# A change to a kernel

A Trainium2 kernel in raw Bass. Each change is traced through the code before it is run; then its result is given, and at the end why.

## The inputs

From the reference program:

~~~python
D_MODEL = 1024
BATCH = 1
SEQ = 2048
DEPTH = 2
DEC_BATCH = 8
DEC_SEQ = 1
PAST_LEN = 4096
PAGE_SIZE = 128
HEAD_DIM = 64
GROUP_W = D_MODEL // 4
CONV_W = GROUP_W
CONV_K = 3
RWKV_W = GROUP_W
RWKV_HEADS = RWKV_W // HEAD_DIM
LORA_W = 64
LORA_A = 64
RWKV_SHIFT_W = 3 * RWKV_W + LORA_W + LORA_A
MLA_HEADS = GROUP_W // HEAD_DIM
Q_RANK = 256
KV_RANK = 128
NOPE_DIM = 64
ROPE_DIM = 32
V_DIM = HEAD_DIM
MLA_W = MLA_HEADS * V_DIM
N_MEM = 256
MEM_HEADS = 4
MEM_W = MEM_HEADS * HEAD_DIM
D_MIX = CONV_W + RWKV_W + MLA_W + MEM_W
IN_SPLITS = (CONV_W, CONV_W, CONV_W, CONV_W, RWKV_SHIFT_W, RWKV_W, Q_RANK, KV_RANK, ROPE_DIM, MLA_W, MEM_W, MEM_W)
D_IN = 4 * CONV_W + RWKV_SHIFT_W + RWKV_W + Q_RANK + KV_RANK + ROPE_DIM + MLA_W + 2 * MEM_W
RWKV_SPLITS = (RWKV_W, RWKV_W, RWKV_W, LORA_W, LORA_A)
Q_BLOCK = 128
RMS_EPS = 1e-6
LNX_EPS = 64e-5
ROPE_BASE = 10000.0
DECAY_SCALE = 0.6065306597
MLA_SCALE = (NOPE_DIM + ROPE_DIM) ** -0.5
NEG_INF = -1e30
~~~

The reference program's inputs, by name, type and shape:

~~~text
x_prompt: float32 [1, 2048, 1024]
x_sample: float32 [8, 1, 1024]
cache_ckv: float32 [2, 320, 128, 128]
cache_krope: float32 [2, 320, 128, 32]
cache_mem_k: float32 [2, 8, 256, 4, 64]
cache_mem_v: float32 [2, 8, 256, 4, 64]
state_conv: float32 [2, 8, 2, 256]
state_rwkv_shift: float32 [2, 8, 896]
state_rwkv: float32 [2, 8, 4, 64, 64]
page_table: int32 [8, 32]
mem_prompt: float32 [1, 256, 1024]
pre_norm_g: float32 [2, 1024]
post_norm_g: float32 [2, 1024]
w_in: float32 [2, 1024, 3360]
w_out: float32 [2, 1024, 1024]
conv_w: float32 [2, 3, 256]
rwkv_mu: float32 [2, 896]
rwkv_w0: float32 [2, 256]
rwkv_w2: float32 [2, 64, 256]
rwkv_a0: float32 [2, 256]
rwkv_a2: float32 [2, 64, 256]
rwkv_k_k: float32 [2, 256]
rwkv_k_a: float32 [2, 256]
rwkv_r_k: float32 [2, 4, 64]
rwkv_lnx_g: float32 [2, 256]
rwkv_lnx_b: float32 [2, 256]
mla_q_norm_g: float32 [2, 256]
mla_w_uq: float32 [2, 256, 384]
mla_kv_norm_g: float32 [2, 128]
mla_w_uk: float32 [2, 128, 4, 64]
mla_w_uv: float32 [2, 128, 4, 64]
mem_norm_g: float32 [2, 1024]
w_mem_k: float32 [2, 1024, 256]
w_mem_v: float32 [2, 1024, 256]
~~~

## The kernel

This version passes the check below. Parts that the changes do not touch are left out, as marked.

~~~python
from contextlib import ExitStack
import concourse.bass as bass
import numpy as np
from concourse import mybir
F32 = mybir.dt.float32
BF16 = mybir.dt.bfloat16
I32 = mybir.dt.int32
ALU = mybir.AluOpType
ACT = mybir.ActivationFunctionType
AX = mybir.AxisListType.X
MULT, ADD, SUB, POW, MAX, MIN = ALU.mult, ALU.add, ALU.subtract, ALU.pow, ALU.max, ALU.min
P = 128
D = 1024
KD = D // P
L = 2
S = 2048
NS = 8
T = 256
NB = S // T
IT = NB + 1
# ... lines 21 to 33 left out
STEPS = sum((b // 2 + 1) * 8 for b in range(NB))
GROUPS = [("wlal", 1792, 128), ("k", 1280, 256), ("r", 1024, 256), ("v", 1536, 256), ("ckv", 2432, 192),
# ... lines 36 to 89 left out
def rope_tables():
    half = RD // 2
    inv = np.power(np.float32(10000.0), (-np.arange(half, dtype=np.float32) / np.float32(half)))
    pos = np.concatenate([np.arange(S), np.full(NS, PAST)]).astype(np.float32)
# ... lines 94 to 96 left out
class Block:
    def __init__(self, l, block, m=None, e=None):
        self.m, self.e = m, e
        self.l, self.block, self.prompt = l, block, block is not None
        self.px = l * IT + block + 1 if self.prompt else l * IT
        self.ot = l * IT + (block if self.prompt else NB)
        if self.prompt:
            self.it, self.ip, self.tok, self.n, self.tiles = l * NB + block, l * NB + block, block * T, T, 2
        else:
            self.n, self.tiles = NS, 1
        self.ns = NS if block == 0 else 0
        self.unit = l * NS + block - 1 if block else None
        self.steps = 0
        self.turns = self.prompt and block + 1 < NB
        self.last = self.prompt and block + 1 == NB
        self.bank = 0 if self.last else 4
        self.fast = bool(block)
        self.fp = l * (NB - 1) + block - 1 if self.fast else None
class Sig:
    def __init__(self, ctx, nc, name, n, base=0):
        self.h, self.n, self.base = ctx.enter_context(nc.semaphore(name)), n, base
    def at(self, it, k):
        return it * self.n + (k + self.base)
def build_program(nc, a):
    ctx = ExitStack()
    with ctx:
# ... lines 123 to 137 left out
        pr = sb("pr", [P, 7, T + 1])
# ... lines 139 to 157 left out
        xin = sb("xin", [P, 2, D])
        st = sb("st", [P, 48]); xsum = sb("xsum", [P, 16])
# ... lines 160 to 191 left out
        xn = swaa[:, :, :].rearrange("p a t -> p (a t)")
# ... lines 193 to 201 left out
        mst = [[st[:, 16 + 4 * i:20 + 4 * i] for i in range(4)], [mm4[:, i, :] for i in range(4)]]
# ... lines 203 to 211 left out
        psum, rsum, rinv = ml[:, 48:80].rearrange("p (r k) -> p r k", k=4), ml[:, 80:88], ml[:, 88:96]
        inv64 = T3[:, :, :].rearrange("p a (b d) -> p (a b) d", d=64)
        whole = lambda t: t[:, :, :].rearrange("p a (b q) -> p a b q", b=2)
        PTe = [[whole(t) for t in (T1, T2, T3, eP)],
               [pr[:, 2 * i:2 * i + 2, 1:1 + T].rearrange("p a (b q) -> p a b q", b=2) for i in range(3)] + [whole(Ls)]]
        junk = mix[:, :, :].rearrange("p k t -> p (k t)")
        Q96f = Q96[:, :, :].rearrange("p h t -> p (h t)")
        fst = Q96f[:, 0:5 * P]
        shn = Q96f[0:NS, 0:896]
        cvn = qr[0:2 * NS, 0, :]
        memx = hT[:, :, :].rearrange("p k t -> p (k t)")[:, 0:2 * D].rearrange("p (j d) -> p j d", j=2)
        xfirst = kv[:, 4096:6144].rearrange("p (j d) -> p j d", j=2)
        memT = kv[:, 8192:10240].rearrange("p (k n) -> p k n", k=KD)
        xq = xin[:, :, :].rearrange("p j d -> p (j d)").rearrange("p (t c) -> p t c", c=256)
        winf = win[:, :, :].rearrange("p s n -> p (s n)")
        win2 = [win[:, s, 0:KD * 256].rearrange("p (k n) -> p k n", k=KD) for s in range(2)]
        win7 = [win[:, s, :].rearrange("p (m k n) -> p m k n", m=7, k=KD // 2) for s in range(2)]
        Gf = G[:, :, :, :].rearrange("p h a t -> p (h a t)")
        KRf = KR[:, :, :, :, :].rearrange("p a j k t -> p (a j k t)")
        XXf = XX[:, :, :, :].rearrange("p h a t -> p (h a t)")
        pieces = [Gf[:, 0:1024], Gf[:, 1024:2048], KRf, Sm[:, :, :].rearrange("p a k -> p (a k)")]
        krg = OO[:, :, :].rearrange("p a t -> p (a t)")
        kTs = [PT[:, 0, :, :].rearrange("p i t -> p (i t)"), PT[:, 1, :, :].rearrange("p i t -> p (i t)"),
               Bp[:, :, :].rearrange("p a t -> p (a t)"), Kt[:, :, :].rearrange("p a t -> p (a t)")]
        krT = [XXf[:, 0:512], aa[:, :, :].rearrange("p a t -> p (a t)")]
        dS, Pb = XXf[:, 512:768], XXf[:, 768:896]
        QLd = QLz[:, :].rearrange("p (c x) -> p c x", x=36)[:, :, 0:NH]
# ... lines 239 to 244 stand in the diff
        state = lambda o: kv[:, o:o + 512].rearrange("p (b j) -> p b j", j=64)
        S0, SD, SW = [state(1536), state(3584)], [state(5632), state(11264)], state(3072)
        e4 = [kv[:, 11776:12288], kv[:, 1024:1536]]
        shn2, cvn2 = [kv[0:NS, 1536:2048], kv[0:NS, 3584:3968]], kv[0:NS, 11776:12032]
        def small(o, k, rows=slice(0, P)):
            return kv[rows, 7680 + o:7680 + o + k * NS].rearrange("p (k b) -> p k b", b=NS)
        spr, sT1, sT2, sT3, ssw, saa = small(0, 7), small(56, 2), small(72, 2), small(88, 7), small(144, 2), small(160, 2)
        seP, sB, sbon, syy, ssq, sinv, sqd = (small(o, k) for o, k in ((176, 2), (192, 2), (208, 2), (224, 2), (240, 3), (264, 2), (280, 2)))
        half_rows = slice(0, RD)
        skrr, skrp = small(296, 1, half_rows)[:, 0, :], small(304, 1, half_rows)[:, 0, :]
        sQ96, sqr, stmp = small(312, 4, slice(0, NOPE)), small(344, 4, half_rows), small(376, 4, half_rows)
        scs, sge, su = small(408, 2), small(424, 8), small(488, 2)
        sown, sownr = small(88, 4), small(376, 4, half_rows)
        ssab = kv[:, 7680 + 424:7680 + 440]
        cko, krs = kv[0:NS, 5632:5760], kv[0:NS, 5760:5792]
        T1f, T2f, T3f = (t[:, :, :].rearrange("p a t -> p (a t)") for t in (T1, T2, T3))
        def K(name, n=None, m=P):
            w = dict(CONSTS)[name] if n is None else n
            return cst[0:m, COFF[name]:COFF[name] + w]
        def V(name, i=0, n=1):
            return vec[:, VOFF[name] + i:VOFF[name] + i + n]
        def mx(B):
            return mix if B.prompt else smix
        ident, bones, ones = K("ident"), K("bones"), K("ones")
        mgram = K("mgram").rearrange("p (a q) -> p a q", a=3)
        mlev = K("mlev").rearrange("p (a q) -> p a q", a=6)
        def bc(ap, shape):
# ... lines 272 to 281 left out
        s_mem = {n: sig("mem_" + n, c, int(n == "out")) for n, c in dict(ss=2, xn=2, tp=2, hT=4, kv=2, kvr=1, kt=1, out=64, pw=2, pr=2).items()}
# ... lines 283 to 289 left out
        s_xl = sig("residual_loaded", 16)
# ... lines 291 to 377 left out
        s_wou = sig("w_out_used", KD, base=1)
        s_os = sig("out_squares_summed", 1)
        s_of = sig("residual_added", 1, base=1)
        s_od = sig("residual_stored", 16, base=1)
# ... lines 382 to 408 left out
        xres, csd, wfast = a["xres"], a["cs"], a["wfast"]
# ... lines 410 to 417 left out
        def prompt_rows(l, tok):
            rows = xres[l, tok:tok + T, :] if l else a["x_prompt"][0, tok:tok + T, :]
            return rows.rearrange("(t p) d -> p t d", p=P)
        def sample_rows(l):
            return xres[l, S:S + NS, :] if l else a["x_sample"][:, 0, :]
        blk = ctx.enter_context(nc.Block())
# ... lines 424 to 441 left out
        def prompt_loop(eng, body, l):
            for m in range(NB // 2):
                for e in range(2):
                    body(Block(l, m * 2 + e, m, e), m, e)
# ... lines 446 to 468 left out
        def _(sp):
# ... lines 470 to 473 left out
            def memory_loads(l):
                sl = bass.ds(l, 1)
                sp.wait_ge(s_pj.h, s_pj.at(l * NB, 0))
# ... lines 477 to 484 left out
                if l:
                    sp.wait_ge(s_od.h, s_od.at((l - 1) * IT + 1, 0))
                sp.dma_start(xfirst, prompt_rows(l, 0)).then_inc(s_xf.h, 16)
            for l in range(L):
# ... lines 489 to 495 left out
                def load_x(px, tok):
# ... lines 497 to 499 left out
                    rows = xres[l, tok:tok + T, :] if l else a["x_prompt"][0, tok:tok + T, :]
# ... lines 501 to 503 left out
                if l == 0:
                    sp.wait_ge(s_const.h, 32)
                    sp.dma_start(xin[NS:P, 0, :], a["x_prompt"][0, 0:P - NS, :]).then_inc(s_const.h, 16)
                    sp.dma_start(xin[0:NS, 0, :], sample_rows(l)).then_inc(s_x.h, 16)
# ... lines 508 to 510 left out
                sp.wait_ge(s_od.h, s_od.at(l * IT, 0))
                for p in (0, RD, NOPE):
                    sp.dma_start(scs[p:p + RD, :, :], csd[:, :, S:S + NS].rearrange("c p t -> p c t")).then_inc(s_scs.h, 16)
# ... lines 514 to 526 left out
                def block(B):
                    rope_rows(B)
                    for g in range(2 if B.block else 0, NG):
                        if g == 3 and B.block:
                            store_rows(B.ot - 1, B.tok - T)
                        if g == 11:
# ... lines 533 to 535 left out
                            out_weights(B.ot, B.ip, 0)
                            out_weights(B.ot, B.ip, 1)
                        if g == 6 and B.turns:
                            sp.wait_ge(s_od.h, s_od.at(B.ot, 0))
# ... lines 540 to 562 left out
                def store_rows(ot, tok):
                    sp.wait_ge(s_of.h, s_of.at(ot, 1))
                    o = xres[l + 1:l + 2, bass.ds(tok, T), :].rearrange("a (t p) d -> p (a t) d", p=P)
                    sp.dma_start(o, xin[:, :, :]).then_inc(s_od.h, 16)
# ... lines 567 to 571 left out
                def in_weights(ip, g):
                    _, c0, w = GROUPS[g]
                    i = pair_of(g)
                    if ip % NB and i is not None:
                        pair_weights(ip, g, i)
                        return
                    if g < 2:
                        sp.wait_ge(s_pj.h, s_pj.at(ip - 1, LAST[NG - 2 + g] + 1) if ip % NB else s_pj.at(ip, 0))
# ... lines 580 to 582 left out
                    src = a["w_in"][sl, :, c0:c0 + w].rearrange("a (p k) n -> p (a k) n", k=KD)
                    for k0, k1 in ([(0, KD)] if c0 else [(1, KD), (0, 1)]):
                        sp.dma_start(win2[g % 2][:, k0:k1, 0:w], src[:, k0:k1, :]).then_inc(s_wi[g % 2].h, 16)
                def pair_weights(ip, g, i):
                    s, fp = g % 2, l * (NB - 1) + ip % NB - 1
# ... lines 588 to 601 left out
                def out_weights(it, ip, i):
                    last = ip % NB == NB - 1
                    if i < 2:
                        sp.wait_ge(s_wou.h, s_wou.at(it, 0))
# ... lines 606 to 609 left out
                    else:
                        sp.wait_ge(s_wou.h, s_wou.at(it, i - 3))
# ... lines 612 to 615 left out
                def prompt_block(B, m, e):
                    block(B)
                    if B.block + 1 < NB:
                        in_weights(B.ip + 1, 0)
                    for i in range(2, 4):
                        out_weights(B.ot, B.ip, i)
                    if B.block + 1 < NB:
                        in_weights(B.ip + 1, 1)
                    out_weights(B.ot, B.ip, 4)
                    out_weights(B.ot, B.ip, 5)
                    if B.block < 4:
                        out_weights(B.ot, B.ip, 6)
                        out_weights(B.ot, B.ip, 7)
                    if B.turns:
                        sp.wait_ge(s_xn.h, s_xn.at(B.px + 1, 2))
                    else:
                        sp.wait_ge(s_od.h, s_od.at(B.ot, 0))
                    sp.dma_start(xin[:, :, :], prompt_rows(l, B.tok)).then_inc(s_xl.h, 16)
                    for i in range(6 if B.block > 3 else KD, KD):
                        out_weights(B.ot, B.ip, i)
                    memory_rows(B.unit + 1 if B.block else l * NS, B.it)
                    if B.block == 0:
                        sp.wait_ge(s_mem["kvr"].h, s_mem["kvr"].at(l, 1))
                        for b in range(NS):
                            sp.dma_start(S0[b // 4][:, 2 * (b % 4):2 * (b % 4) + 2, :],
                                         a["state_rwkv"][sl, b].rearrange("a (p h) i j -> (h i) (a p) j", p=2)).then_inc(s_sl.h, 16)
                    sample_stores(B.block)
                def sample_stores(block):
                    if block == 0:
                        sp.wait_ge(s_sac.h, s_sac.at(l, SAC["queries"]))
                        sp.dma_start(a["ckv"][sl, S:S + NS, :].rearrange("a p c -> p (a c)"), cko).then_inc(s_sco.h, 16)
                        sp.dma_start(a["krope"][sl, S:S + NS, :].rearrange("a p c -> p (a c)"), krs).then_inc(s_sco.h, 16)
                    elif block == 3:
                        sp.wait_ge(s_sdv.h, s_sdv.at(l, SDV["out"]))
                        for b in range(NS):
                            sp.dma_start(a["st_s"][sl, b].rearrange("a (p h) i j -> (h i) (a p) j", p=2),
                                         SD[b // 4][:, 2 * (b % 4):2 * (b % 4) + 2, :]).then_inc(s_sts.h, 16)
                    elif block == 4:
                        sp.wait_ge(s_srr.h, s_srr.at(l, 1))
                        shift = a["shift_s"][sl].rearrange("a b c -> (a b) c")
                        sp.dma_start(shift[:, 0:512], shn2[0]).then_inc(s_sts.h, 16)
                        sp.dma_start(shift[:, 512:896], shn2[1]).then_inc(s_sts.h, 16)
                        sp.dma_start(a["conv_s"][sl, :, 1, :].rearrange("a b c -> (a b) c"), cvn2).then_inc(s_sts.h, 16)
                        sp.dma_start(a["conv_s"][sl, :, 0, :].rearrange("a b c -> (a b) c"),
                                     a["state_conv"][sl, :, 1, :].rearrange("a b c -> (a b) c")).then_inc(s_sts.h, 16)
                prompt_loop(lambda: sp, prompt_block, l)
# ... lines 662 to 667 stand in the diff
                sp.dma_start(a["conv_p"][sl].rearrange("a k c -> (a k) c"), fst[0:2, P:3 * P]).then_inc(s_state.h, 16)
# ... lines 669 to 676 stand in the diff
            sp.wait_ge(s_co.h, L * NB * s_co.n + 1)
            sp.wait_ge(s_sco.h, L * s_sco.n)
            sp.wait_ge(s_mem["out"].h, L * s_mem["out"].n + 1)
        @blk.tensor
        def _(pe):
            def mm(out, lhsT, rhs, start=True, stop=True):
                return pe.matmul(out, lhsT, rhs, start=start, stop=stop, skip_group_check=True)
            def tr(out, in_, w):
                return pe.transpose(out, in_, ident[0:w, 0:w])
            def turn_vectors(l):
                pe.wait_ge(s_lvl.h, s_lvl.at(l, s_lvl.n))
                mm(PP[7][:, 0:NVEC], vecrow[:, :], ident[0:NVEC, 0:NVEC]).then_inc(s_vt.h, 1)
            def turn_memory(l):
                for j in range(2):
                    pe.wait_ge(s_mem["xn"].h, s_mem["xn"].at(l, j + 1))
                    for dt in range(KD):
                        c = (dt % 2) * T + j * P
                        last = tr(PP[dt // 2][:, c:c + P], memx[:, j, dt * P:(dt + 1) * P], P)
                    last.then_inc(s_mem["tp"].h, 1)
            def turn_x(px, rows, j, k=1, bank=6):
                pe.wait_ge(s_xn.h, s_xn.at(px, j + k))
                for dt in range(KD):
                    last = tr(PP[bank + dt // 4][:, (dt % 4) * P:(dt % 4 + 1) * P], rows.rearrange("p (c k) -> p k c", k=KD)[:, dt, :], P)
                last.then_inc(s_xt.h, k)
            def halves(bank, n, parts=P):
                return PP[bank][0:parts, :].rearrange("p (a t) -> p a t", a=2)[:, :, 0:n]
            def tile(B, t, k0=0, k1=KD):
                g, i, c, f = TILES[t]
# ... lines 705 to 837 left out
            def lora(B):
                pe.wait_ge(s_of.h, s_of.at(B.ot, 0))
                pe.wait_ge(s_lor.h, s_lor.at(B.it, 1))
                for p in range(2):
                    for r0, bank in ((0, 4), (64, 5)):
                        last = mm(halves(bank, B.n)[:, p, :], w2a2[r0:r0 + 64, p * P:(p + 1) * P],
                                  pr[r0:r0 + 64, 6, 1:1 + B.n])
# ... lines 845 to 855 left out
            def rwkv_chunks(B):
# ... lines 857 to 863 left out
                def natural(j):
# ... lines 865 to 867 left out
                    for p in range(2):
                        for i, src in enumerate((pr[:, 4 + p, 1 + j * P:1 + (j + 1) * P], Kt[:, p, j * P:(j + 1) * P],
# ... lines 870 to 1042 left out
            def attention_out(B):
                if B.prompt:
# ... lines 1045 to 1087 left out
            def group_norm(B, part):
                if part == 0:
                    pe.wait_ge(s_yr.h, s_yr.at(B.ip, 4))
                    if B.prompt:
# ... lines 1092 to 1097 left out
            def project_out(B):
                w = min(B.n, P)
                if B.last:
                    prompt_states(B.l)
                    pe.wait_ge(s_mix.h, s_mix.at(B.ot, 1))
                pe.wait_ge(s_uvr.h, s_uvr.at(B.ip, 1))
                for i0, k in enumerate(OUT_ORDER):
                    if k == 6:
                        pe.wait_ge(s_mix.h, s_mix.at(B.ot, 1))
                    if B.prompt:
                        pe.wait_ge(s_wo[i0 % 4].h, s_wo[i0 % 4].at(B.ip, 16 * (i0 // 4 + 1)))
                    if B.prompt:
                        sample_step(B, i0)
                    wo = woutq[i0 % 4] if B.prompt and not B.last else woutd[i0]
                    if k == 2 and B.prompt:
                        pe.wait_ge(s_lvr.h, s_lvr.at(B.it, 1))
                    for j in range(B.tiles):
# ... lines 1115 to 1119 left out
                    last.then_inc(s_wou.h, 1)
                    if B.last and i0 < 7:
                        decode(B.unit + 1, i0 + 1)
            def project_sample(B, i0, halves):
# ... lines 1124 to 1129 left out
                if halves[-1] == 1:
                    last.then_inc(s_wou.h, 1)
# ... lines 1132 to 1196 left out
            def decode(n, slot):
# ... lines 1198 to 1211 left out
                def rotary(half):
                    if half == 0:
                        if b < NS - 1:
                            pe.wait_ge(s_of.h, s_of.at(n // NS * IT + b + 1, 0))
# ... lines 1216 to 1283 left out
            for l in range(L):
# ... lines 1285 to 1289 left out
                for j in range(2):
                    for k in range(KD):
                        if j == 0 and k % 2 == 0:
                            pe.wait_ge(s_mem["hT"].h, s_mem["hT"].at(l, k // 2 + 1))
                        if j == 1 and k == KD // 2:
                            turn_x(l * IT, xn, 0, 2, bank=4)
# ... lines 1296 to 1323 left out
                B = Block(l, None)
# ... lines 1325 to 1333 left out
                if l + 1 < L:
                    turn_vectors(l + 1)
                pe.wait_ge(s_mix.h, s_mix.at(B.ot, 1))
                for i0 in range(2, 6):
                    project_sample(B, i0, (0, 1))
                if l + 1 < L:
                    turn_memory(l + 1)
        @blk.vector
        def _(v):
# ... lines 1343 to 1353 left out
            def normalise_memory(l):
                for j in range(2):
                    v.wait_ge(s_mem["ss"].h, s_mem["ss"].at(l, j + 1))
                    last = v.tensor_scalar(st[:, 4 + j:5 + j], st[:, j:j + 1], 1.0 / D, EPS, MULT, ADD)
                    inverse_roots(s_mem["pw"], s_mem["pr"], last, l, j + 1)
                    v.tensor_scalar(memx[:, j, :], memx[:, j, :], st[:, 4 + j:5 + j], None, MULT).then_inc(s_mem["xn"].h, 1)
# ... lines 1360 to 1372 left out
            def turn_rows(B, k0, k1):
# ... lines 1374 to 1377 left out
                if k1 == 8:
                    last.then_inc(s_hT.h, 2)
                    drain()
                    v.tensor_copy(st[:, 47:48], st[:, 46:47]).then_inc(s_xn.h, 2)
            def token_sums(B):
                h = [[hT[:, a * 4:(a + 1) * 4, j * P:(j + 1) * P] for j in range(2)] for a in range(2)]
                v.wait_ge(s_wou.h, s_wou.at(B.ot, 6))
# ... lines 1385 to 1404 left out
            def shift(B, a0, a1, seen):
                n = B.n
                if B.fast and a1 - a0 == 2:
                    take_pair(B, seen // 2 - 1, pr[:, a0:a1, 1:1 + n])
                else:
                    seen_tiles(B, seen)
                cur = pr[:, a0:a1, 1:1 + n]
                d = T3[:, 0:a1 - a0, 0:n]
                v.tensor_copy(halo[:, a0:a1], pr[:, a0:a1, n:n + 1].rearrange("p a o -> p (a o)"))
                v.tensor_tensor(d, pr[:, a0:a1, 0:n], cur, SUB)
# ... lines 1415 to 1418 left out
                v.tensor_copy(pr[:, a0:a1, 0:1], halo[:, a0:a1].unsqueeze(2)).then_inc(s_shift.h, 1)
                drain()
            def bonus(B):
                n = B.n
                v.wait_ge(s_sqd.h, s_sqd.at(B.it, 3))
                v.tensor_tensor(bon[:, :, 0:n], halves(3, n), pr[:, 4:6, 1:1 + n], MULT).then_inc(s_bor.h, 1)
            def rwkv_prepare(B):
                it, n = B.it, B.n
                kx, rx, vx = (pr[:, i:i + 2, 1:1 + n] for i in (2, 0, 4))
# ... lines 1428 to 1621 left out
            def centre(B):
# ... lines 1623 to 1627 left out
                if B.prompt:
# ... lines 1629 to 1678 left out
                v.wait_ge(s_av.h, n0 // 2 + 3 * (m + 1) + s_av.base)
                drain()
                v.tensor_copy(inv64, scalars(rinv, 64)).then_inc(s_on.h, 1)
                return scaled
            def gate_attention(B):
                n = B.n
                v.wait_ge(s_uv.h, s_uv.at(B.ot, 1))
                if B.prompt:
                    x = mix[:, 4:6, :]
                    v.scalar_tensor_tensor(x, x, 0.5, halves(4, n), MULT, MULT)
                    drain()
                    v.tensor_tensor(x, x, halves(freed_banks(B.m)[4], n), MULT).then_inc(s_uvr.h, 1)
                    return
                for p in range(2):
                    v.scalar_tensor_tensor(smix[:, 4 + p, 0:n], smix[:, 4 + p, 0:n], 0.5, sample_values(p), MULT, MULT)
            def memory_max(B, j):
                top, neg, _, _ = mst[j]
                v.wait_ge(s_ms.h, s_ms.at(B.ip, j + 1))
                for h in range(2):
                    v.tensor_reduce(top[:, 2 * h:2 * h + 2], halves(memory_bank(B.m, j, h), T), AX, MAX)
                drain()
                v.tensor_scalar(neg, top, -MEM_SCALE, None, MULT).then_inc(s_mx.h, 1)
            def memory_norm(B, j):
                _, _, total, inv = mst[j]
                v.wait_ge(s_me.h, s_me.at(B.ip, j + 1))
                v.reciprocal(inv, total)
                drain()
                v.tensor_tensor(Pm[j], Pm[j], scalars(inv, T), MULT).then_inc(s_mn.h, 1)
# ... lines 1707 to 1720 stand in the diff
                    inverse_roots(s_pw, s_pr, last, it, (j + 1) * k, k)
                    for i in range(2):
                        q = slice(i * 512, (i + 1) * 512)
                        last = v.scalar_tensor_tensor(xn[0:w, q], PP[B.bank + 2 * j + i][r0 * i:r0 * i + w, :], r, postg[0:w, q], MULT, MULT)
# ... lines 1725 to 1731 stand in the diff
            def sample_head(B):
                l = B.l
                if B.block == 0:
                    latent_squares(B)
                elif B.block == 1:
                    sample_keys(l)
                elif B.block in (2, 3):
                    if B.block == 2:
                        v.wait_ge(s_sac.h, s_sac.at(l, SAC["decay"]))
                    spread(l, 0 if B.block == 2 else 3)
            def latent_squares(B):
                v.wait_ge(s_pa.h, s_pa.at(B.ip, NTILES))
                v.tensor_tensor(ssq[:, 0, :], sproj[:, 7, :], sproj[:, 7, :], MULT)
                v.tensor_tensor(ssq[:, 1:3, :], sproj[:, 9:11, :], sproj[:, 9:11, :], MULT).then_inc(s_sdv.h, 1)
            def sample_latents(B, scaled):
                l, n = B.l, NS
                v.tensor_copy(smq[:, :, :], sproj[:, 11:13, :])
                v.wait_ge(s_scs.h, s_scs.at(l, 112))
                v.tensor_tensor(skrp, sproj[RD:2 * RD, 8, :], scs[RD:2 * RD, 1, :], MULT)
                v.tensor_tensor(skrr, sproj[0:RD, 8, :], scs[0:RD, 0, :], MULT)
                drain()
                v.tensor_tensor(skrr, skrr, skrp, ADD)
                v.wait_ge(s_spe.h, s_spe.at(l, SPE["norms"]))
                v.tensor_scalar(sinv[:, 0, :], PP[0][:, 0:n], 1.0 / R, EPS, MULT, ADD)
                v.tensor_scalar(sinv[:, 1, :], PP[0][:, n:2 * n], 1.0 / 256, EPS, MULT, ADD).then_inc(s_sdv.h, 1)
                v.wait_ge(s_spo.h, s_spo.at(l, 1))
                v.scalar_tensor_tensor(sck[:, :], sproj[:, 7, :], V("kn"), sinv[:, 0, :], MULT, MULT)
# ... lines 1759 to 1953 left out
            def sample_memory(l):
# ... lines 1955 to 1964 left out
                v.tensor_copy(st[:, 47:48], st[:, 46:47]).then_inc(s_mix.h, 1)
            v.memset(st[:, 40:48], 0.0)
# ... lines 1967 to 1973 left out
            for l in range(L):
                if l == 0:
                    read_vectors(0)
                v.memset(pr[:, :, 0:1], 0.0)
# ... lines 1978 to 1997 left out
                v.tensor_copy(st[:, 47:48], st[:, 46:47])
                drain()
                def block(B, m, e):
# ... lines 2001 to 2019 left out
                        sample_prepare(B, scaled)
                    elif B.block == 2:
                        sample_states(B, (0, 1, 2), {1: (0, 4), 2: (4, 8)})
                    elif B.block == 3:
                        sample_states(B, (3, 4), {4: (0, 8)})
                    elif B.block == 4:
                        sample_finish(l)
                    elif B.last:
                        v.wait_ge(s_fp.h, s_fp.at(l, 1))
                        v.tensor_copy(fst[0:7, 0:P], PP[6][0:7, 0:P])
                        v.tensor_copy(fst[0:2, P:3 * P], PP[6][0:2, P:3 * P])
                        v.tensor_copy(fst[0:HD, 3 * P:5 * P], PP[7][0:HD, 0:2 * P]).then_inc(s_fpr.h, 1)
                        decode_operands(B.unit + 1)
                        decode_memory_scores(B.unit + 1)
                        decode_max(B.unit + 1)
                        decode_shift(B.unit + 1)
                    if B.block < 5:
                        drain()
                        v.tensor_copy(st[:, 47:48], st[:, 46:47]).then_inc(s_sbk.h, 1)
                    if B.turns:
                        token_sums(B)
                    if not B.last:
                        residual(B)
                prompt_loop(lambda: v, block, l)
                B, n = Block(l, None), l * NS + NS - 1
                decode_finish(n)
                v.tensor_copy(st[:, 47:48], st[:, 46:47]).then_inc(s_otr.h, 1)
# ... lines 2047 to 2057 stand in the diff
            ctx.enter_context(nc.allow_non_contiguous_dma(reason="rows of small states"))
            vector_rows(act, 0)
            act.wait_ge(s_const.h, 32)
            for l in range(L):
                sl, sn = bass.ds(l, 1), bass.ds(l + 1, 1)
                def memory_squares(l):
                    act.wait_ge(s_mtl.h, s_mtl.at(l, 16))
                    for j in range(2):
                        act.activation(junk[:, j * D:(j + 1) * D], memx[:, j, :], ACT.Square, accum_out=st[:, j:j + 1]).then_inc(s_mem["ss"].h, 1)
                    act.drain()
                if l == 0:
                    memory_squares(0)
                def memory_out():
                    act.wait_ge(s_mem["kvr"].h, s_mem["kvr"].at(l, 1))
                    for j in range(2):
                        act.dma_start(a["mem_k"][sl, j * P:(j + 1) * P, :].rearrange("a m c -> (a m) c"), T1[:, j, :]).then_inc(s_mem["out"].h, 16)
                        act.dma_start(a["mem_v"][sl, j * P:(j + 1) * P, :].rearrange("a m c -> (a m) c"), memV[:, j, :]).then_inc(s_mem["out"].h, 16)
                def rows_of(px):
                    return xfirst if px == l * IT + 1 else xin
                def sum_squares(px, tiles=2, out=flat3(OO)):
                    if px == l * IT + 1:
                        act.wait_ge(s_xf.h, s_xf.at(l, 16))
                    else:
                        act.wait_ge(s_x.h, s_x.at(px, 64))
                    for j in range(tiles):
                        if j:
                            act.drain()
                        act.activation(out[:, 0:D], rows_of(px)[:, j, :], ACT.Square, accum_out=st[:, j:j + 1]).then_inc(s_ss.h, 2 // tiles)
                    act.drain()
                def sum_quarters(px):
                    act.wait_ge(s_x.h, s_x.at(px, 64))
                    for t in range(8):
                        if t == 4:
                            act.drain()
                        last = act.activation(flat3(OO)[:, (t % 4) * 256:(t % 4 + 1) * 256], xq[:, t, :], ACT.Square, accum_out=xsum[:, t:t + 1])
# ... lines 2093 to 2096 left out
                def normalise(px, j, k=1):
                    act.wait_ge(s_xr.h, s_xr.at(px, j + k))
                    rows = rows_of(px)[:, j, :]
                    act.mul(xn[:, :] if px == l * IT else rows, rows, st[:, 4 + j:5 + j]).then_inc(s_xn.h, k)
# ... lines 2101 to 2108 left out
                def take_tile(B, t, o):
# ... lines 2110 to 2123 left out
                    tiles = {7: 7, 17: 9}.get(t, 1) if B.fast else 1
                    act.activation(o, PP[bank][0:o.shape[0], 0:T], ACT.Copy).then_inc(s_pa.h, tiles)
# ... lines 2126 to 2130 left out
                def begin(B):
                    it, n, w = B.it, B.n, min(B.n, P)
                    dst = {"wlal": pr[:, 6:7], "k": pr[:, 2:4], "r": pr[:, 0:2], "v": pr[:, 4:6], "qd": qd,
# ... lines 2134 to 2154 left out
                    def tanh():
                        act.wait_ge(s_shift.h, s_shift.at(it, 1))
                        act.activation(pr[0:64, 6, 1:1 + n], pr[0:64, 6, 1:1 + n], ACT.Tanh).then_inc(s_lor.h, 1)
# ... lines 2158 to 2185 left out
                def decode(n, t):
# ... lines 2187 to 2199 left out
                        rotary(0, 5)
                        act.wait_ge(s_qb.h, s_qb.at(n, 1))
                        act.activation(flat3(SA), PP[7][:, 0:256], ACT.Copy).then_inc(s_qbr.h, 1)
                    elif t == 5:
                        act.wait_ge(s_ds.h, s_ds.at(n, 1))
                        keys(4, 6)
                        keys(5, 7)
                        rotary(1, 8)
                        keys(6, 9)
                        keys(7, 10)
                    elif t == 6:
                        act.wait_ge(s_ds.h, s_ds.at(n, 2))
                        act.activation(dS, PP[7][:, 0:2 * P], ACT.Copy).then_inc(s_dsr.h, 1)
                    elif t == 9:
                        act.wait_ge(s_dm2.h, s_dm2.at(n, 1))
                        sc = PP[6][:, 0:2 * P].rearrange("p (g x) -> p g x", x=32)
                        pb = Pb.rearrange("p (g c h) -> p g c h", g=8, h=NH)
                        for h in range(NH):
                            act.activation(pb[:, :, :, h], sc[:, :, h:16:NH], ACT.Exp, bias=sd[:, 28 + h:29 + h], scale=MLA_SCALE,
                                           accum_out=sd[:, 52 + h:53 + h])
                        act.activation(sd[:, 48:52], sd[:, 32:36], ACT.Exp, scale=MLA_SCALE)
                        act.activation(sd[:, 56:64], sd[:, 40:48], ACT.Exp, scale=MEM_SCALE).then_inc(s_dxe.h, 1)
                    elif t == 10:
                        act.wait_ge(s_dv.h, s_dv.at(n, 1))
                        for j in range(4):
                            last = act.activation(dav4[32 * j:32 * j + NH, :], PP[7][32 * j:32 * j + NH, 256:384], ACT.Copy)
                        last.then_inc(s_dvc.h, 1)
# ... lines 2227 to 2243 stand in the diff
                    act.drain()
                    act.activation(T1[:, :, :], T1[:, :, :], ACT.Exp, scale=-0.5).then_inc(s_rd.h, 1)
                def block(B, m, e):
                    ip = B.ip
                    begin(B)
                    if B.fast:
                        copy_first(B, 6)
                    else:
                        take_tile(B, 15, u[:, 0, 2:2 + T])
                        take_tile(B, 16, u[:, 1, 2:2 + T])
                    def natural(j):
                        act.wait_ge(s_nt.h, s_nt.at(ip, j + 1))
                        for p in range(2):
                            act.activation(nats[j][:, p, :, :], PP[4 + p][:, 0:3 * P].rearrange("p (a t) -> p a t", t=P), ACT.Copy).then_inc(s_ntr.h, 1)
                    def queries(i):
                        act.wait_ge(s_qp.h, s_qp.at(B.it, i + 1))
                        H = slice(2 * i, 2 * i + 2)
                        x = PP[6 + i][:, :].rearrange("p (a t) -> p a t", a=2)
                        act.activation(Q96[0:NOPE, H, :], x[0:NOPE], ACT.Copy)
                        act.activation(qr[NOPE:NOPE + RD, H, :], x[NOPE:NOPE + RD], ACT.Copy)
                        act.activation(Q96[NOPE:NOPE + RD, H, :], x[NOPE + RD:P], ACT.Copy).then_inc(s_qpr.h, 1)
                    def level(lev):
                        for j in range(2):
                            act.wait_ge(s_q.h, s_q.at(ip, lev * 2 + j + 1))
                            if lev:
                                act.wait_ge(s_xx.h, s_xx.at(ip, (lev - 1) * 2 + j + 1))
                            act.activation(Qs[j][:, 0:2, :], PP[2 * j][:, 0:P].rearrange("p (a t) -> p a t", t=64), ACT.Copy)
# ... lines 2271 to 2320 left out
                    def probs(c):
# ... lines 2322 to 2326 left out
                        act.activation(Sm[:, c % 2, 0:w], PP[score_bank(c)][:, 0:w], ACT.Exp, bias=rneg[:, row:row + 1],
                                       scale=MLA_SCALE, accum_out=psum[:, row, kc:kc + 1]).then_inc(s_ae.h, 1)
# ... lines 2329 to 2360 left out
                    for j in range(2):
                        act.wait_ge(s_mx.h, s_mx.at(ip, j + 1))
                        for q in range(4):
                            last = act.activation(Pm[j][:, q, :], PP[memory_bank(m, j, q // 2)][:, (q % 2) * T:(q % 2) * T + T], ACT.Exp,
                                                  bias=mst[j][1][:, q:q + 1], scale=MEM_SCALE, accum_out=mst[j][2][:, q:q + 1])
# ... lines 2366 to 2421 left out
                if l + 1 < L:
                    memory_squares(l + 1)
                finish(Block(l, None))
        @blk.gpsimd
        def _(pool):
# ... lines 2427 to 2439 left out
            def x_roots(px, tiles=2):
                k = 2 // tiles
                for j in range(tiles):
                    pool.wait_ge(s_ss.h, s_ss.at(px, j + k))
                    pool.tensor_tensor(st[:, 4 + j:5 + j], st[:, j:j + 1], zerof[:, 0:1], ADD)
                    pool.drain()
                    pool.tensor_scalar(st[:, 4 + j:5 + j], st[:, 4 + j:5 + j], 1.0 / D, EPS, MULT, ADD)
                    pool.drain()
                    pool.tensor_tensor(st[:, 4 + j:5 + j], st[:, 4 + j:5 + j], mhalf[:, :], POW).then_inc(s_xr.h, k)
# ... lines 2449 to 2453 left out
            def out_roots(B):
                w, k = min(B.n, P), 2 // B.tiles
                for j in range(B.tiles):
                    root(s_pw, s_pr, B.ot, (j + 1) * k, st[0:w, 32 + j:33 + j], k)
            for l in range(L):
                def memory_roots(l):
                    for j in range(2):
                        root(s_mem["pw"], s_mem["pr"], l, j + 1, st[:, 4 + j:5 + j])
# ... lines 2462 to 2489 left out
                    else:
                        pool.wait_ge(s_wst[s].h, stored(l, s, 32 * (n - 1)))
                    pool.tensor_tensor(win7[s][:, 4], A[1][0], A[1][1], ADD)
                    pool.drain()
                    pool.tensor_tensor(second, win7[s][:, 4], A[0][0], SUB)
                    pool.drain()
                    pool.tensor_tensor(win7[s][:, 5], A[1][1], second, SUB)
                    pool.tensor_tensor(win7[s][:, 6], A[0][1], second, SUB).then_inc(s_ws.h, 1)
                def block(B, m, e):
                    if not B.block:
                        for i in range(3):
                            weight_sums(B, i)
                    pool.wait_ge(s_wi[0].h, s_wi[0].at(B.ip, loads_of_slot(4)))
                    pool.tensor_copy(win2[0][:, :, 160:176], win2[0][:, :, 144:160])
                    pool.tensor_copy(win2[0][:, :, 176:192], win2[0][:, :, 128:144]).then_inc(s_kc.h, 1)
                    if not B.block:
                        for i in range(3, NPAIR):
                            weight_sums(B, i)
                    pool.wait_ge(s_y.h, s_y.at(B.ip, 4))
                    for q in range(3):
                        gather(B.block, q)
                    if B.turns:
                        row_roots(B.px + 1)
                    pool.wait_ge(s_mo.h, s_mo.at(B.ip, 1))
                    gather(B.block, 3)
                    gather(B.block, 4)
                    step = {0: SDV["roots"], 1: SDV["key_roots"], 4: SDV["variance"]}
# ... lines 2517 to 2526 stand in the diff
         ("mem_k", (L, NM, 256)), ("mem_v", (L, NM, 256)), ("conv_p", (L, 2, 256)), ("conv_s", (L, NS, 2, 256)),
         ("shift_p", (L, 896)), ("shift_s", (L, NS, 896)), ("st_p", (L, NH, HD, HD)), ("st_s", (L, NS, NH, HD, HD))]
def kernel(**inputs):
    import concourse.bacc as bacc
    import ml_dtypes
    from concourse.bass_utils import run_bass_kernel_spmd
    nc = bacc.Bacc("TRN2", target_bir_lowering=False, num_devices=1, dynamic_dma_scratch_size=2048)
    arrays = {k: np.ascontiguousarray(x) for k, x in inputs.items()}
    arrays["cst"] = constants()
    arrays["cs"] = rope_tables()
    q, c = np.arange(P)[:, None], np.arange(P)[None, :]
    arrays["fm"] = np.where(c <= q, 0.0, NEG).astype(ml_dtypes.bfloat16)
    args = {k: nc.dram_tensor(f"in_{k}", x.shape, mybir.dt.from_np(x.dtype), kind="ExternalInput").ap()
            for k, x in arrays.items()}
    for k, shape in _OUTS:
        args[k] = nc.dram_tensor(f"out_{k}", shape, F32, kind="ExternalOutput").ap()
    args["wfast"] = nc.dram_tensor("wfast", (L, NPAIR, P, 7 * KD // 2 * P), F32, kind="Internal").ap()
    build_program(nc, args)
    r = run_bass_kernel_spmd(nc, [{f"in_{k}": x for k, x in arrays.items()}], core_ids=[0])
    g = {k: r.results[0][f"out_{k}"] for k, _ in _OUTS}
    return (g["xres"][L, :S][None], g["xres"][L, S:S + NS][:, None],
            g["ckv"][:, :S][:, None], g["ckv"][:, S:][:, :, None],
            g["krope"][:, :S][:, None], g["krope"][:, S:][:, :, None],
            g["mem_k"].reshape(L, 1, NM, NH, HD), g["mem_v"].reshape(L, 1, NM, NH, HD),
            g["conv_p"][:, None], g["conv_s"], g["shift_p"][:, None], g["shift_s"],
            g["st_p"][:, None], g["st_s"])
~~~

## The check

Each version is built for the chip and then run in the instruction-level simulator with its race detector on. The run must end, and the outputs must be finite and agree with the reference within bounds. A version can fail by a data race, a semaphore race, a deadlock, NaN or inf, wrong values, a read of memory that it has not written, or a refusal by the build. The simulator fills memory that was never written with NaN and refuses most reads of bytes that still belong to an earlier tile.

## Change 1, to the kernel above

~~~diff
--- before.py
+++ after.py
@@ -239,6 +239,7 @@
         dmk, dmv = bon, cxs
         dmt = nat[:, :, :, :].rearrange("p a b t -> p (a b t)")[:, 0:512].rearrange("p (a t) -> p a t", a=2)
         krp = qr[0:RD, 1, :]
+        srows = pr[0:NS, 0:4, 1:1 + T]
         woutq = [wout[:, 0, :], wout[:, 1, :], flat4(PT), flat4(XX)]
         woutd = [wout[:, 0, :], wout[:, 1, :]] + [winf[:, i * D:(i + 1) * D] for i in range(4)] \
             + [kv[:, 6144 + i * D:6144 + (i + 1) * D] for i in range(2)]
@@ -662,6 +663,9 @@
                 B = Block(l, None)
                 if l + 1 < L:
                     memory_loads(l + 1)
+                sp.wait_ge(s_xl.h, s_xl.at(B.ot - 1, 16))
+                sp.wait_ge(s_wou.h, s_wou.at(B.ot - 1, 1))
+                sp.dma_start(srows, sample_rows(l).rearrange("p (q d) -> p q d", d=T)).then_inc(s_xl.h, 16)
                 store_rows(B.ot - 1, S - T)
                 sp.wait_ge(s_fpr.h, s_fpr.at(l, 1))
                 sp.dma_start(a["shift_p"][sl, :].rearrange("a (n p) -> (a n) p", p=P), fst[0:7, 0:P]).then_inc(s_state.h, 16)
@@ -669,8 +673,6 @@
                 for h in range(NH):
                     c = 3 * P + h * HD
                     sp.dma_start(a["st_p"][sl, h].rearrange("a i j -> (a i) j"), fst[0:HD, c:c + 64]).then_inc(s_state.h, 16)
-                sp.wait_ge(s_od.h, s_od.at(B.ot, 0))
-                sp.dma_start(xin[0:NS, 0, :], sample_rows(l)).then_inc(s_xl.h, 16)
             sp.wait_ge(s_od.h, L * IT * s_od.n + 1)
             sp.wait_ge(s_state.h, L * s_state.n + 1)
             sp.wait_ge(s_sts.h, L * s_sts.n)
@@ -1707,14 +1709,15 @@
             def memory_out(B):
                 v.wait_ge(s_mo.h, s_mo.at(B.ip, 1))
                 v.scalar_tensor_tensor(mix[:, 6:8, :], mix[:, 6:8, :], 0.5, halves(2, T), MULT, MULT).then_inc(s_mix.h, 1)
-            def residual(B):
+            def residual(B, j0=0, j1=None):
                 w, it = min(B.n, P), B.ot
                 r0 = 0 if B.prompt else 32
                 v.wait_ge(s_xl.h, s_xl.at(it, 16))
                 v.wait_ge(s_os.h, s_os.at(it, 1))
-                for j in range(B.tiles):
+                c0 = 8 if B.prompt else 12
+                for j in range(j0, j1 or B.tiles):
                     r = st[0:w, 32 + j:33 + j]
-                    v.tensor_tensor(r, st[0:w, 8 + 2 * j:9 + 2 * j], st[0:w, 9 + 2 * j:10 + 2 * j], ADD)
+                    v.tensor_tensor(r, st[0:w, c0 + 2 * j:c0 + 1 + 2 * j], st[0:w, c0 + 1 + 2 * j:c0 + 2 + 2 * j], ADD)
                     drain()
                     last = v.tensor_scalar(r, r, 1.0 / D, EPS, MULT, ADD)
                     k = 2 // B.tiles
@@ -1725,7 +1728,10 @@
                     if j == 0 and B.prompt:
                         last.then_inc(s_o0.h, 1)
                     drain()
-                    last = v.tensor_tensor(xin[0:w, j, :], xin[0:w, j, :], xn[0:w, :], ADD)
+                    if B.prompt:
+                        last = v.tensor_tensor(xin[0:w, j, :], xin[0:w, j, :], xn[0:w, :], ADD)
+                    else:
+                        last = v.tensor_tensor(srows, srows, xn[0:w, :].rearrange("p (a t) -> p a t", t=T), ADD)
                     if j == B.tiles - 1:
                         last.then_inc(s_of.h, 1)
                     drain()
@@ -2047,11 +2053,13 @@
                 gate_attention(B)
                 drain()
                 sample_memory(l)
-                residual(Block(l, NB - 1))
                 if l + 1 < L:
                     read_vectors(l + 1)
                     normalise_memory(l + 1)
+                residual(Block(l, NB - 1), 0, 1)
+                if l + 1 < L:
                     take_memory(l + 1)
+                residual(Block(l, NB - 1), 1, 2)
                 residual(B)
         @blk.scalar
         def _(act):
@@ -2227,17 +2235,16 @@
                 def finish(B):
                     it, w = B.ot, min(B.n, P)
                     r0 = 0 if B.prompt else 32
+                    c0 = 8 if B.prompt else 12
                     act.wait_ge(s_wou.h, s_wou.at(it, KD))
-                    if not B.prompt:
-                        act.wait_ge(s_of.h, s_of.at(it, 0))
                     for j in range(B.tiles):
                         for i in range(2):
                             last = act.activation(junk[0:w, (2 * j + i) * 512:(2 * j + i + 1) * 512], PP[B.bank + 2 * j + i][r0 * i:r0 * i + w, :], ACT.Square,
-                                                  accum_out=st[0:w, 8 + 2 * j + i:9 + 2 * j + i])
+                                                  accum_out=st[0:w, c0 + 2 * j + i:c0 + 1 + 2 * j + i])
                     last.then_inc(s_os.h, 1)
                     if not B.prompt:
                         act.wait_ge(s_of.h, s_of.at(it, 1))
-                        act.dma_start(xres[sn, S:S + NS, :].rearrange("a p d -> p (a d)"), xin[0:NS, 0, :]).then_inc(s_od.h, 16)
+                        act.dma_start(xres[sn, S:S + NS, :].rearrange("a p (q d) -> p (a q) d", d=T), srows).then_inc(s_od.h, 16)
                 def variance_root(B):
                     act.wait_ge(s_rw.h, s_rw.at(B.it, 2))
                     act.activation(T1[:, :, :], T1[:, :, :], ACT.Ln)
@@ -2517,10 +2524,12 @@
                     if B.block in step:
                         pool.wait_ge(s_sdv.h, s_sdv.at(l, step[B.block]))
                         pool.tensor_tensor(sinv, sinv, mhalf[:, :].unsqueeze(2).broadcast_to([P, 2, NS]), POW).then_inc(s_spo.h, 1)
-                    out_roots(B)
+                    if not B.last:
+                        out_roots(B)
                 prompt_loop(lambda: pool, block, l)
                 if l + 1 < L:
                     memory_roots(l + 1)
+                out_roots(Block(l, NB - 1))
                 out_roots(Block(l, None))
     return nc
 _OUTS = [("xres", (L + 1, S + T, D)), ("ckv", (L, S + NS, R)), ("krope", (L, S + NS, RD)),
~~~

### Trace

1. The hunks, in order.
   - A new view `srows = pr[0:NS, 0:4, 1:1 + T]`, 8 x 4 x 256.
   - SP, after `memory_loads(l + 1)`: waits on `s_xl` and `s_wou`, then loads the sample rows into `srows` with `s_xl` +16.
   - SP: the old wait on `s_od.at(B.ot, 0)` and the load into `xin[0:NS, 0, :]` go.
   - Vector `residual`: new `j0`, `j1`. Square sums are at st columns 8 to 11 for a prompt block and 12, 13 for the sample. The sample add goes to `srows`.
   - Vector tail of a layer: `read_vectors` and `normalise_memory` come first, then residual tile 0 of block 7, `take_memory`, residual tile 1, and the sample residual.
   - Scalar `finish`: columns 12, 13 for the sample, the wait `s_of.at(it, 0)` goes, and the store reads `srows`.
   - Pool: `out_roots` of block 7 moves behind `memory_roots(l + 1)`.

2. Shapes. `sample_rows(l)` is [8, 1024], and `"p (q d) -> p q d"` with d=256 gives [8, 4, 256], the shape of `srows`. The add's `xn[0:w, :]` with w=8 is viewed the same way. The store side, `"a p (q d) -> p (a q) d"` with a=1, gives [8, 4, 256] too. All operands are F32-style SBUF rows starting at partition 0, which is legal.

3. Is `pr` free when the load lands? SP waits on `s_wou.at(B.ot - 1, 1)`. With n=8 and base 1 this is 7*8+2 = 58 at l=0, met by the first output step of block 7. On TensorE, `natural` and the `PTe[1]` reads of `pr` stand before that matmul, and matmuls complete in program order. The printed decode aliases (`PT`, `Bp`, `Kt`, `XX`, `aa`, `bon`, `cxs` among others) avoid `pr`. The next layer's `v.memset(pr[:, :, 0:1], 0.0)` touches column 0, while `srows` starts at column 1. Nothing printed conflicts.

4. Counts of `s_xl`. Block 7 at l=0 has it=7 and waits for 8*16 = 128. SP itself waits for 128 before issuing the sample load, so only block 7's load can satisfy the vector's 128. The sample's 144 needs all of its own 16. This closes.

5. Counts of `s_od`. SP's store of block 7 and ScalarE's sample store may now be in flight together, since the removed wait ordered them. Is there a wait between their totals? The printed one that follows is `s_od.at(l * IT, 0)` at the next layer, which needs both in full. The wait in `memory_loads` concerns only block 0's store. Lines 497 to 499 and 508 to 510 are left out, so the sample's reload in the next layer cannot be checked.

6. Removed `s_of.at(it, 0)` in `finish`. It kept the sample's squares off the st columns of block 7. Block 7 reads 8 to 11, the sample writes 12 and 13, and the `mst` columns start at 16. The PSUM is apart as well: `self.bank = 0 if self.last else 4` puts block 7 in banks 0 to 3 and the sample in banks 4 and 5. `junk` is scratch written by ScalarE. This is closed as far as printed.

7. Pool order against vector order. The vector first asks for the memory roots 1 and 2, then `s_pw` 1 and 2 of block 7, then the sample's. Pool serves `memory_roots(l + 1)`, `out_roots(Block(l, NB - 1))`, `out_roots(Block(l, None))`. The orders agree. At l=1 no memory roots are asked for or served, which also agrees.

8. The vector's new order against TensorE, at l=0. TensorE's tail is `turn_vectors(1)`, a wait for `s_mix` of the sample, `project_sample` for 2 to 5, and `turn_memory(1)`. Can `read_vectors(1)` starve? It needs the turn in PP[7], which needs `s_lvl`. The sample's `s_mix` comes from `sample_memory`, already issued. No printed line makes TensorE wait for block 7's `s_of` here; 1325 to 1333 and 1124 to 1129 are not shown.

9. Which banks does `turn_memory(1)` write? `c = (dt % 2) * T + j * P` and `tr(PP[dt // 2][:, c:c + P], ...)`. For j=0: dt 0 goes to PP[0] 0:128, dt 1 to PP[0] 256:384, dt 2 and 3 to PP[1], and so on to dt 7 in PP[3] 256:384. For j=1: columns 128:256 and 384:512. Together the two trips overwrite all of banks 0 to 3. Its only wait is `s_mem["xn"].at(l, j + 1)`, and the function is printed whole.

10. Who still needs banks 0 to 3? `residual` of block 7 reads `PP[B.bank + 2 * j + i]`: PP[0] and PP[1] for j=0, PP[2] and PP[3] for j=1. Before the change both reads preceded `normalise_memory(l + 1)` on the vector queue, so the xn increments implied that they were done. Now the `s_mem["xn"]` increments come first.

11. Tile 0, by hand. The vector increments xn to 3 and then 4. It enters `residual(Block(0, 7), 0, 1)`, adds two columns, drains, exchanges with Pool through `inverse_roots`, and reads PP[0][:, 0:512] and PP[1]. Meanwhile TensorE may pass the xn waits and write PP[0] and PP[1]. Does some wait in the residual order these? It waits on `s_xl`, `s_os` and the root; none comes from a `turn_memory` transpose. Does TensorE wait on `s_o0` or `s_of`? Not between `project_sample` and `turn_memory`, nor inside the latter. The write and the read are unordered, in the same bank and the same quadrants. The Trainium skill's PSUM page makes a simultaneous TensorE write and VectorE read of one bank and quadrant a collision error, so bank access must be guarded by a semaphore.

12. Tile 1. `take_memory(1)` consumes all transposes in banks 0 to 3, and only then does `residual(..., 1, 2)` read PP[2] and PP[3]. Those hold transposed memory rows instead of block 7's output, so rows 1920 to 2047 come out wrong on every schedule that ends. The conflict of step 11 comes earlier.

13. Could a left-out TensorE wait close it? A wait for block 7's `s_of` before `turn_memory` would need residual j=1, which follows `take_memory`, which needs `turn_memory`: a circle. A hidden wait on `s_o0` could guard tile 0 but not save tile 1. ScalarE's squares over banks 0 to 3 read before xn only if `finish` of block 7 precedes `memory_squares(1)`; that line is left out.

14. Weighing. No hidden wait of this kind makes the version sound. On the printed lines the first fault is the unordered pair: transposes of `turn_memory(1)` into PP[0] and PP[1] against the vector's read of block 7's projection. The stale tile 1 (wrong values) comes after it, and a deadlock would need an unseen wait. The forecast is a data race.

Verdict before the run: it fails with a data race (chance of passing: 4 in 100).

### Result

The version failed with a data race.

~~~text
PsumBankConflict: PSUM bank conflict (core 0): DVE READ(bank0) and the earlier PE WRITE(bank0) both use PSUM bank 0, partitions 0-31, and nothing orders them: the earlier instruction is PE instruction #8904 and engine DVE is only synchronized with PE instructions through #8886.
Prior Instruction I-12165 :  PE Matmult out=[dt.float32@bank0_set+384:[[512, 128], [1, 128]]] in=[dt.float32@cst_set:[[1481, 128], [1, 128]], dt.float32@hT_set+1152:[[2112, 128], [1, 128]]] start_tensor_calc=True stop_tensor_calc=True is_transpose=True tile_size=(128, 128) tile_position=(0, 0) 
Current Instruction I-27381 : DVE TensorScalarPtr wait:S[root_done]>=15 out=[dt.float32@swaa_set:[[1024, 128], [1, 512]]] in=[dt.float32@bank0_set:[[512, 128], [1, 512]], dt.float32@st_set+32:[[48, 128], [1, 1]], dt.float32@postg_set:[[1024, 128], [1, 512]]] op0=AluOpType.mult reverse0=False op1=AluOpType.mult reverse1=False apply_transpose=False is_tensor_scalar_addr=False is_scalar_tensor_tensor=True is_tensor_tensor_scan=False negate_second_output=False 
~~~

## Trying a fix

Step 11 found it: PE #8904 is a turn_memory transpose into bank 0 (+384 is dt 1, j 1), DVE is synchronized only through #8886, and its root_done>=15 read is tile 0. Step 12's clobbered tile 1 needs take_memory behind both reads, and TensorE must wait for s_of.

~~~diff
--- before.py
+++ after.py
@@ -1340,4 +1340,5 @@
                     project_sample(B, i0, (0, 1))
                 if l + 1 < L:
+                    pe.wait_ge(s_of.h, s_of.at(B.ot, 0))
                     turn_memory(l + 1)
         @blk.vector
@@ -2058,7 +2059,7 @@
                     normalise_memory(l + 1)
                 residual(Block(l, NB - 1), 0, 1)
+                residual(Block(l, NB - 1), 1, 2)
                 if l + 1 < L:
                     take_memory(l + 1)
-                residual(Block(l, NB - 1), 1, 2)
                 residual(B)
         @blk.scalar
~~~

At l=0, s_of.at(8, 0) is 9, reached by block 7's last add, behind all its reads of banks 0 to 3 and, through s_os, ScalarE's squares. The sample's increment comes later on the same queue. Both residual tiles now precede take_memory, so no circle forms, and Pool's order still agrees. What remains is a hidden user of pr, of st columns 12 and 13, or of the overlapping s_od stores; a pass is likelier than not. Chance of passing: 77 in 100.

The patched version gave wrong values.

~~~text
output 0 (1, 2048, 1024): relative error 6.138e-06 (under 2e-2 is asked for); farthest at (0, 1472, 783): -1.099495530128479 for -1.0993711948394775
output 1 (8, 1, 1024): relative error 8.337e-01 (under 2e-2 is asked for); farthest at (5, 0, 507): -2.5542705059051514 for 3.2096469402313232
output 2 (2, 1, 2048, 128): relative error 2.250e-06 (under 2e-2 is asked for); farthest at (1, 0, 576, 44): 0.43362706899642944 for 0.4336569011211395
output 3 (2, 8, 1, 128): relative error 9.961e-01 (under 2e-2 is asked for); farthest at (1, 6, 0, 12): -3.5022165775299072 for 1.5176671743392944
output 4 (2, 1, 2048, 32): relative error 2.265e-06 (under 2e-2 is asked for); farthest at (1, 0, 1217, 6): -0.7014083862304688 for -0.7013788223266602
output 5 (2, 8, 1, 32): relative error 9.301e-01 (under 2e-2 is asked for); farthest at (1, 1, 0, 19): 2.131622552871704 for -1.8859591484069824
[cut]
~~~

### A second try, on top of the first

The bank conflict is gone; a second fault that it hid now shows. In the six outputs before the cut, the prompt's errors are near 1e-6 and the sample's outputs 1, 3 and 5 are at 0.83 to 0.996, with 3 and 5 farthest in layer 1. A correct layer 0 beside an unrelated layer 1 gives about 1. Printed code loads sample rows into `xin[0:NS, 0, :]` only at l=0, while `rows_of` gives `xin` for px = l * IT. So layer 1 likely inherits what layer 0's sample add left there; the change moved that sum to `srows`, leaving block 7's rows. The sum must land in `xin` again, after block 7's store has read it. The vector add can do both, keeping the early load into `srows`, without touching hidden waits.

~~~diff
--- before.py
+++ after.py
@@ -1733,5 +1733,7 @@
                         last = v.tensor_tensor(xin[0:w, j, :], xin[0:w, j, :], xn[0:w, :], ADD)
                     else:
-                        last = v.tensor_tensor(srows, srows, xn[0:w, :].rearrange("p (a t) -> p a t", t=T), ADD)
+                        v.wait_ge(s_od.h, s_od.at(it, 0))
+                        last = v.tensor_tensor(xin[0:w, j, :].rearrange("p (a t) -> p a t", t=T), srows,
+                                               xn[0:w, :].rearrange("p (a t) -> p a t", t=T), ADD)
                     if j == B.tiles - 1:
                         last.then_inc(s_of.h, 1)
@@ -2246,5 +2248,5 @@
                     if not B.prompt:
                         act.wait_ge(s_of.h, s_of.at(it, 1))
-                        act.dma_start(xres[sn, S:S + NS, :].rearrange("a p (q d) -> p (a q) d", d=T), srows).then_inc(s_od.h, 16)
+                        act.dma_start(xres[sn, S:S + NS, :].rearrange("a p d -> p (a d)"), xin[0:NS, 0, :]).then_inc(s_od.h, 16)
                 def variance_root(B):
                     act.wait_ge(s_rw.h, s_rw.at(B.it, 2))
~~~

The new wait, s_od.at(8, 0) = 129 at l=0, is met by block 7's store, which needs only block 7's s_of, already given, so no circle forms. The sample's own store follows the sample's s_of and cannot fill that count. `xin` then holds the new sample rows, as in the passing kernel, and `srows` is free once they are added. The risk left is a different hidden cause for layer 1's sample input, which the error sizes make unlikely. Chance of passing: 90 in 100.

The patched version passed the check.

The second run shows the bank conflict gone; the third bears out the `xin` reading, a guess at left-out lines. No run tested either half of the last patch alone, and the patched version was not run on a chip. "needs only block 7's s_of" is false: that store also stands behind SP's `s_xl` and `s_wou` waits and behind `memory_loads(l + 1)`, part of which is left out, so that no circle forms is borne out by the run and not by the printed lines alone. The first try's list of what remains missed the later reader of `xin`. The patch cures both faults but gives up overlapping the two stores and `take_memory` between the tiles.

## Why change 1 failed

The deciding rule is in the Trainium skill's PSUM page: accesses by two engines to one bank and quadrant need ordering. That page says an overlap raises `PSUM_COLLISION` and readers mostly get wrong data. Even without overlap, the transposes can replace the projection before it is read. A chip would be exposed to harm (not run).

In the original kernel the vector's own order protected these lines: `residual(Block(l, NB - 1))` stood before `normalise_memory(l + 1)`, so both tiles were read before the xn increments. The first try supplies that order by a wait on TensorE and leaves `normalise_memory(l + 1)` early.

The second fault follows another rule: when the computation of a value that a buffer carries into the next layer moves elsewhere, either that buffer must still receive the value or its later readers must be moved too. Before the change, `last = v.tensor_tensor(xin[0:w, j, :], xin[0:w, j, :], xn[0:w, :], ADD)` left the sample's new rows in `xin`. That the next layer takes them from there is likely but not shown, since the lines around its load are left out.

The trace in hindsight. Steps 9 to 12 hold for the first fault: the banks of `turn_memory`, its only kind of wait, the moved xn increments, and the tile 1 that stands behind `take_memory`. That tile 1 would have come out stale was not run, and it rests partly on `take_memory`, whose body is left out. Step 5 left open the sample's reload in the next layer, and the second fault lay there. The trace followed where the sample's sum goes and how it is stored, but not who later reads `xin`. The patched version writes the sum there again, behind block 7's store, and passes. Step 13's order of `finish` against `memory_squares` still rests on a left-out line. In the patched version `turn_memory` waits for block 7's `s_of`, and the residual behind it waits for `s_os`, so ScalarE's squares come before the transposes whichever way that order goes.

To carry over. When work on one engine is moved ahead of a read of PSUM, list what its semaphore increments release on other engines, and check whether the released instructions write the banks still to be read. When a result is moved to another buffer, find each later reader of the old one, in the next layer too.
